# A change to a kernel

A Trainium2 kernel in Tile for eight cores. Each change is traced through the code before it is run; then its result is given, and at the end why.

## The inputs

From the reference program:

~~~python
D_MODEL = 2048
BATCH = 1
SEQ = 256
DEPTH = 1
BRANCH_W = D_MODEL // 2
N_BRANCHES = 3
CONV_A_WIDTH = 31
ATT_PATTERNS = ((128, 1), (512, 4), (2048, 16))
ATT_GROUPS = len(ATT_PATTERNS)
ATT_HEADS = 8
ATT_HEAD_DIM = BRANCH_W // ATT_HEADS
ATT_W = ATT_GROUPS * ATT_HEADS * ATT_HEAD_DIM
ATT_BLOCK = 128
CONV_C_WIDTH = 3
OFF_Q = 2 * BRANCH_W
OFF_K = OFF_Q + ATT_W
OFF_V = OFF_K + ATT_W
OFF_C = OFF_V + ATT_W
OFF_G = OFF_C + 3 * BRANCH_W
N_IN = OFF_G + N_BRANCHES * D_MODEL
MOE_EXPERTS = 64
MOE_TOPK = 8
MOE_GROUPS = 8
MOE_TOPK_GROUPS = 4
MOE_FFN = D_MODEL // 8
MOE_SHARED_FFN = MOE_FFN
MOE_ROUTED_SCALE = 2.5
MOE_BLOCK = 128
LN_EPS = 1e-5
NEG_INF = -1e30
kernel_name = "hybrid_gated_conformer_dilated_shortconv_moe"
_drawn_inputs = setup_float32
def setup_float32(seed: int = 0) -> dict:
    key = jax.random.key(0)
    ks = jax.random.split(key, 21)
    L, D, F = DEPTH, D_MODEL, MOE_FFN
    beta = (8.0 * DEPTH) ** -0.25
    def nrm(k, shape, scale):
        return jax.random.normal(k, shape, jnp.float32) * scale
    return {
        "x": nrm(ks[0], (BATCH, SEQ, D), 1.0),
        "w_in": nrm(ks[1], (L, D, N_IN), D ** -0.5),
        "conv_a_w": nrm(ks[2], (L, CONV_A_WIDTH, BRANCH_W), CONV_A_WIDTH ** -0.5),
        "conv_a_b": nrm(ks[3], (L, BRANCH_W), 0.01),
        "ln_a_g": 1.0 + nrm(ks[4], (L, BRANCH_W), 0.01),
        "ln_a_b": nrm(ks[5], (L, BRANCH_W), 0.01),
        "conv_c_w": nrm(ks[6], (L, CONV_C_WIDTH, BRANCH_W), CONV_C_WIDTH ** -0.5),
        "w_branch": nrm(ks[7], (L, N_BRANCHES, BRANCH_W, D), BRANCH_W ** -0.5),
        "w_out": nrm(ks[8], (L, D, D), D ** -0.5 * beta),
        "ln1_g": 1.0 + nrm(ks[9], (L, D), 0.01),
        "ln1_b": nrm(ks[10], (L, D), 0.01),
        "router_w": nrm(ks[11], (L, D, MOE_EXPERTS), D ** -0.5),
        "router_bias": nrm(ks[12], (L, MOE_EXPERTS), 0.01),
        "w_gate": nrm(ks[13], (L, MOE_EXPERTS, D, F), D ** -0.5),
        "w_up": nrm(ks[14], (L, MOE_EXPERTS, D, F), D ** -0.5),
        "w_down": nrm(ks[15], (L, MOE_EXPERTS, F, D), F ** -0.5 * beta),
        "ws_gate": nrm(ks[16], (L, D, MOE_SHARED_FFN), D ** -0.5),
        "ws_up": nrm(ks[17], (L, D, MOE_SHARED_FFN), D ** -0.5),
        "ws_down": nrm(ks[18], (L, MOE_SHARED_FFN, D), MOE_SHARED_FFN ** -0.5 * beta),
        "ln2_g": 1.0 + nrm(ks[19], (L, D), 0.01),
        "ln2_b": nrm(ks[20], (L, D), 0.01),
    }
def setup_float32(seed=0):
    import zlib
    import numpy as np
    out = dict(_drawn_inputs(seed))
    spreads = {}
    factors = {'conv_a_b': 3.419, 'ln_a_g': 4.488, 'ln_a_b': 10.77, 'ln2_g': 33.893, 'ln2_b': 33.377}
    for name, (base, spread) in spreads.items():
        noise = np.random.default_rng([zlib.crc32(name.encode()), seed]).standard_normal(out[name].shape)
        drawn = base * np.exp(spread * noise) if base else spread * noise
        out[name] = __import__('jax').numpy.asarray(drawn.astype(out[name].dtype))
    for name, factor in factors.items():
        out[name] = (out[name] * factor).astype(out[name].dtype)
    return out
def setup_inputs():
    return {k: jnp.asarray(v).astype(jnp.bfloat16) for k, v in setup_float32(0).items()}
~~~

## The kernel

This version passes the check below.

~~~python
import math
import ml_dtypes
import numpy as np
import concourse.bass as bass
import concourse.tile as tile
from concourse import mybir
BF = mybir.dt.bfloat16
F32 = mybir.dt.float32
I32 = mybir.dt.int32
ACT = mybir.ActivationFunctionType
ALU = mybir.AluOpType
AX = mybir.AxisListType
SH = ("core_a", "core_b", "hbm")
ALPHA = 2.0 ** 0.25
EPS = 1e-5
OFF_G = 14336
DEPTH = 4
def input_shard_spec():
    return {
        "conv_a_w": (None, None, SH),
        "conv_a_b": (None, SH),
        "ln_a_g": (None, SH),
        "ln_a_b": (None, SH),
        "conv_c_w": (None, None, SH),
        "w_branch": (None, None, None, SH),
        "w_out": (None, SH, None),
        "w_gate": (None, SH, None, None),
        "w_up": (None, SH, None, None),
        "w_down": (None, SH, None, None),
        "ws_gate": (None, None, SH),
        "ws_up": (None, None, SH),
        "ws_down": (None, SH, None),
    }
def _const_bf():
    c = np.zeros((128, 12, 128), np.float32)
    c[:, 0] = np.eye(128)
    p = np.arange(128)
    c[:, 7] = (p[:, None] % 16 == p[None, :] % 16) / 2048.0
    c[:, 8] = np.triu(np.ones((128, 128)), 1) + 512 * np.eye(128)
    c[:, 9] = 1.0
    c[:, 10:12] = np.arange(256).reshape(1, 2, 128)
    q = np.arange(128)[:, None]
    k = np.arange(128)[None, :]
    for g, dil in enumerate((1, 4, 16)):
        same = (q - k) % dil == 0
        c[:, 1 + g] = np.where((k <= q) & same, 0.0, -1e30)
        c[:, 4 + g] = np.where(same & ((k >= q) if g == 0 else True), 0.0, -1e30)
    return c.reshape(128, 1536).astype(ml_dtypes.bfloat16)
def _tab():
    e0 = [0, 1, 11, 12, 13, 2, 5, 18]
    e1 = [8, 3, 6, 9, 4, 7, 10, 19]
    t = np.zeros((8, 4), np.int32)
    t[:, 0] = e0
    t[:, 1] = e1
    t[7, 2] = 1
    return t
def kernel(tc, ins, outs):
    nc = tc.nc
    out = outs[0]
    x = ins["x"][0]
    w_in = ins["w_in"][0]
    cbf_d = nc.inline_tensor(_const_bf(), name="cbf")
    tab_d = nc.inline_tensor(_tab(), name="tab")
    from contextlib import ExitStack
    with ExitStack() as es:
        pool = lambda name, bufs, **kw: es.enter_context(tc.tile_pool(name=name, bufs=bufs, **kw))
        cst = pool("cst", 1)
        ring = pool("ring", 20)
        wk = pool("wk", 1)
        psum = pool("ps", 4, space=bass.MemoryType.PSUM)
        def gu(shape, dt=F32):
            return psum.tile(shape, dt, name="gu", tag="gu", bufs=4)
        def keep_warm(n):
            p = psum.tile([128, 512], F32, name="ps", tag="ps")
            for _ in range(n):
                nc.tensor.matmul(p[:], ident, cbf[:, 8:12, :].rearrange("p a b -> p (a b)"), start=True, stop=True)
        def ps(shape, dt=F32, **kw):
            return psum.tile(shape, dt, name="ps", tag="ps", **kw)
        X0 = cst.tile([128, 8, 256], BF, name="X0")
        X1 = cst.tile([128, 8, 2, 256], BF, name="X1")
        G8 = cst.tile([128, 8, 4], F32, name="G8")
        AC = [cst.tile([128, 8, 256], BF, name=f"AC{n}") for n in range(3)]
        RS = cst.tile([128, 2, 8, 256], BF, name="RS")
        HF = cst.tile([128, 4096], BF, name="HF")
        HA = HF[:].rearrange("p (t m c) -> p m t c", m=8, t=2)
        W2 = cst.tile([128, 2, 8], F32, name="W2")
        Z = cst.tile([128, 16, 256], BF, name="Z")
        nc.gpsimd.memset(Z[:], 0.0)
        MX = Z[:].rearrange("p a b -> p (a b)")
        cbf = cst.tile([128, 12, 128], BF, name="cbf")
        cbf_v = cbf_d[:, :].rearrange("p (a b) -> p a b", a=12)
        nc.scalar.dma_start(out=cbf[:, 0:1, :], in_=cbf_v[:, 0:1, :])
        xn = wk.tile([128, 2, 2048], BF, name="xn", tag="xn")
        xr = x.rearrange("(t p) d -> p t d", p=128)
        for q in range(4):
            nc.scalar.dma_start(out=xn[:, :, q * 512:(q + 1) * 512], in_=xr[:, :, q * 512:(q + 1) * 512])
        pid = nc.partition_id()
        blk0 = nc.sync.value_load(tab_d[bass.ds(pid, 1), 0:1], min_val=0, max_val=19)
        cf = cst.tile([128, 2, 128], F32, name="cf")
        one_f = cst.tile([128, 1], F32, name="one_f")
        ident = cbf[:, 0, :]
        identf = cf[:, 0, :]
        blkones = cf[:, 1, :]
        wq = []
        gate = [None]
        depth = [4]
        SYNC = mybir.DependencyInfo(mybir.DependencyClass.Sync, mybir.DependencyReason.DATA)
        def wdma(dst, src):
            d = nc.sync.dma_start(out=dst, in_=src)
            if gate[0] is not None:
                tc.add_manual_dep(d.ins, gate[0].name, SYNC)
                gate[0] = None
            if len(wq) >= depth[0]:
                tc.add_manual_dep(d.ins, wq[-depth[0]].name, SYNC)
            wq.append(d.ins)
        def wload(src, shape):
            t = ring.tile([128, 2048], BF, name="w", tag="w")
            v = t[:]
            if len(shape) == 2:
                v = v.rearrange("p (a b) -> p a b", b=shape[1])
            h = shape[0] // 2
            for a in range(2):
                wdma(v[:, a * h:a * h + h], src[:, a * h:a * h + h])
            return v
        win_k = w_in.rearrange("(k p) c -> p k c", p=128)
        def win_piece(col):
            return [wload(win_k[:, 8 * h:8 * h + 8, bass.ds(col, 256)], (8, 256)) for h in range(2)]
        pieces = [win_piece(blk0 * 1024 + 256 * j) for j in range(4)]
        blk1 = nc.sync.value_load(tab_d[bass.ds(pid, 1), 1:2], min_val=0, max_val=19)
        pieces += [win_piece(blk1 * 1024 + 256 * j) for j in range(4)]
        depth[0] = 3
        gpieces = [win_piece(pid * 256 + OFF_G + 2048 * n) for n in range(2)]
        wb = [wload(ins["w_branch"][0, n].rearrange("(r p) d -> p r d", p=128), (8, 256)) for n in range(3)]
        wo = [wload(ins["w_out"][0, 128 * j:128 * j + 128, :], (2048,)) for j in range(2)]
        kr = lambda nm, e: ins[nm][0, e].rearrange("(k p) f -> p k f", p=128)
        wg, wu, wd = [], [], []
        def load_gu(e):
            wg.append([wload(kr("w_gate", e)[:, 8 * h:8 * h + 8], (8, 256)) for h in range(2)])
            wu.append([wload(kr("w_up", e)[:, 8 * h:8 * h + 8], (8, 256)) for h in range(2)])
        CH = [(0, 512), (512, 512), (1024, 512), (1536, 256), (1792, 256)]
        def load_down(c):
            c0, w = CH[c]
            n = 1024 // w
            t = {}
            for g in range(8 // n - 1, -1, -1):
                t[g] = wload(ins["w_down"][0, n * g:n * g + n, :, c0:c0 + w].rearrange("e (f p) d -> p (e f) d", p=128), (2 * n, w))
            wd.append(lambda e, f: t[e // n][:, (e % n) * 2 + f, :])
        wsc = cst.tile([128, 16, 64], BF, name="wsc")
        wss2 = []
        for j, nm in enumerate(("ws_gate", "ws_up")):
            wss2.append(wk.tile([128, 16, 32], BF, name="wss", tag=("hl", "hTh")[j]))
            wdma(wss2[j][:], ins[nm][0].rearrange("(p k) f -> p k f", k=16))
        wsd = cst.tile([32, 2048], BF, name="wsd")
        wdma(wsd[:], ins["ws_down"][0])
        load_gu(0)
        load_gu(1)
        ET = mybir.EngineType
        order = es.enter_context(tc.manual_schedule(engines={ET.PE, ET.Activation, ET.DVE, ET.Pool}))
        is7v = nc.vector.value_load(tab_d[bass.ds(pid, 1), 2:3], min_val=0, max_val=1)
        is7a = nc.scalar.value_load(tab_d[bass.ds(pid, 1), 2:3], min_val=0, max_val=1)
        warm = cst.tile([1, 2], F32, name="warm")
        nc.vector.memset(warm[:], 0.0)
        nc.scalar.activation(warm[:, 0:1], warm[:, 1:2], ACT.Tanh)
        xT = wk.tile([128, 16, 256], BF, name="xT", tag="xT")
        for g in range(4):
            pt = ps([128, 4, 256], BF)
            for kk in range(4):
                for t in range(2):
                    k = 4 * g + kk
                    nc.tensor.transpose(pt[:, kk, 128 * t:128 * t + 128], xn[:, t, 128 * k:128 * k + 128], ident)
            (nc.vector.tensor_copy if g % 2 else nc.scalar.copy)(xT[:, 4 * g:4 * g + 4, :], pt[:])
        rows = cst.tile([37, 128], BF, name="rows")
        nc.scalar.dma_start(out=rows[0:31, :], in_=ins["conv_a_w"][0])
        nc.scalar.dma_start(out=rows[31:34, :], in_=ins["conv_c_w"][0])
        nc.scalar.dma_start(out=rows[34:35, :], in_=ins["conv_a_b"][:, :])
        nc.scalar.dma_start(out=rows[35:36, :], in_=ins["ln_a_g"][:, :])
        nc.scalar.dma_start(out=rows[36:37, :], in_=ins["ln_a_b"][:, :])
        nc.scalar.dma_start(out=cbf[:, 1:, :], in_=cbf_v[:, 1:, :])
        nc.gpsimd.memset(one_f[:], 1.0)
        nc.gpsimd.tensor_copy(cf[:, 0, :], ident)
        nc.gpsimd.tensor_copy(cf[:, 1, :], cbf[:, 7, :])
        lnp = cst.tile([128, 4, 256], BF, name="lnp")
        for j, nm in enumerate(("ln1_g", "ln1_b", "ln2_g", "ln2_b")):
            nc.scalar.dma_start(out=lnp[:, j, :],
                                in_=ins[nm][0].rearrange("(q o c) -> q o c", q=8, o=1).broadcast_to([8, 16, 256]))
        xs = cst.tile([128, 2, 256], BF, name="xs")
        for t in range(2):
            nc.scalar.dma_start(out=xs[:, t, :], in_=x[bass.ds(pid * 32 + 16 * t, 16), :].rearrange("i (q c) -> q i c", q=8))
        rwb = cst.tile([128, 16, 64], BF, name="rwb")
        nc.scalar.dma_start(out=rwb[:], in_=ins["router_w"][0].rearrange("(k p) e -> p k e", p=128))
        rbias = cst.tile([32, 64], BF, name="rbias")
        nc.scalar.dma_start(out=rbias[:], in_=ins["router_bias"][:, :].broadcast_to([32, 64]))
        def proj_half(p, pc, t):
            for k in range(16):
                nc.tensor.matmul(p[:, t, :], pc[k // 8][:, k % 8, 128 * t:128 * t + 128], xT[:, k, :],
                                 start=(k == 0), stop=(k == 15))
        def proj_piece(pc):
            p = gu([128, 2, 256])
            for t in range(2):
                for k in range(16):
                    nc.tensor.matmul(p[:, t, :], pc[k // 8][:, k % 8, 128 * t:128 * t + 128], xT[:, k, :],
                                     start=(k == 0), stop=(k == 15))
            return p
        groups = [list(range(8))]
        shared = [X0, X1, G8, *AC, RS, HF, W2]
        with tc.collective(replica_groups=groups, shared_outs=[s[:] for s in shared], sems=30) as cc:
            sems = list(cc.sems)
            def bcast(dst, src, **kw):
                s = sems.pop()
                inc = cc.remote_dma_broadcast_einops(dst, src, remote_sem=s, **kw)
                cc.wait_inc(s, inc, acquire=[dst])
            def evac(j, p):
                for t in range(2):
                    T = 2 * j + t
                    d = (T % 2) * 8 + T // 2 - T
                    pos = T + (is7v if j < 4 else is7a) * d if d else T
                    (nc.vector.tensor_copy if j < 4 else nc.scalar.copy)(Z[:, bass.ds(pos, 1), :], p[:, t:t + 1, :])
            G = [wk.tile([128, 2, 256], F32, name=f"G{n}", tag="G", bufs=3) for n in range(3)]
            act = [wk.tile([128, 256], BF, name=f"act{n}") for n in range(3)]
            F = lambda shape, nm, **kw: wk.tile(shape, F32, name=nm, **kw)
            for j in range(4):
                evac(j, proj_piece(pieces[j]))
                if j == 0:
                    pp = ps([128, 64], BF)
                    nc.tensor.transpose(pp[:, 0:37], rows[:, :], ident[0:37, 0:37])
                    prm = cst.tile([128, 37], F32, name="prm")
                    nc.vector.tensor_copy(prm[:, 31:35], pp[:, 31:35])
                    nc.vector.tensor_scalar(prm[:, 0:31], pp[:, 0:31], 0.5, None, ALU.mult)
                    nc.vector.tensor_scalar(prm[:, 35:37], pp[:, 35:37], 0.5, None, ALU.mult)
            bcast(X0[:], Z[:, 0:8, :], rearrange="R p S f -> S p R f")
            for j in range(4, 8):
                evac(j, proj_piece(pieces[j]))
                if j == 4:
                    th = F([128, 256], "th", tag="sel", bufs=4)
                    nc.scalar.activation(th[:], X0[:, 1, :], ACT.Tanh, scale=0.5)
                    ap_ = F([128, 286], "apad")
                    nc.vector.memset(ap_[:, 0:30], 0.0)
                    nc.vector.scalar_tensor_tensor(ap_[:, 30:286], th[:], 1.0, X0[:, 0, :], ALU.add, ALU.mult)
                    ca = F([128, 2, 256], "ca", tag="ca")
                    cg = F([128, 256], "cg", tag="sel", bufs=4)
                    ct = F([128, 256], "ct", tag="sel", bufs=4)
                    NG = 5
                    nc.vector.tensor_scalar(ca[:, 0], ap_[:, 0:256], prm[:, 0:1], prm[:, 34:35], ALU.mult, ALU.add)
                    nc.vector.tensor_scalar(ca[:, 1], ap_[:, 1:257], prm[:, 1:2], None, ALU.mult)
                    nc.gpsimd.tensor_scalar(cg[:], ap_[:, 31 - NG:287 - NG], prm[:, 31 - NG:32 - NG], None, ALU.mult)
                    for tp in range(32 - NG, 31):
                        nc.gpsimd.tensor_scalar(ct[:], ap_[:, tp:tp + 256], prm[:, tp:tp + 1], None, ALU.mult)
                        nc.gpsimd.tensor_tensor(cg[:], cg[:], ct[:], ALU.add)
                    for tp in range(2, 31 - NG):
                        c_ = ca[:, tp % 2]
                        nc.vector.scalar_tensor_tensor(c_, ap_[:, tp:tp + 256], prm[:, tp:tp + 1], c_, ALU.mult, ALU.add)
                    nc.vector.tensor_tensor(ca[:, 0], ca[:, 0], ca[:, 1], ALU.add)
                    nc.vector.tensor_tensor(ca[:, 0], ca[:, 0], cg[:], ALU.add)
                    nc.vector.tensor_tensor(ca[:, 1], ca[:, 0], ca[:, 0], ALU.mult)
                    cp = F([128, 258], "cp")
                    nc.vector.memset(cp[:], 0.0)
                    nc.vector.tensor_tensor(cp[:, 2:258], X0[:, 3, :], X0[:, 4, :], ALU.mult)
                    cacc = F([128, 256], "cacc", tag="sel", bufs=4)
                    nc.vector.tensor_scalar(cacc[:], cp[:, 0:256], prm[:, 31:32], None, ALU.mult)
                    for tp in range(1, 3):
                        nc.vector.scalar_tensor_tensor(cacc[:], cp[:, tp:tp + 256], prm[:, 31 + tp:32 + tp], cacc[:], ALU.mult, ALU.add)
                    nc.vector.tensor_tensor(act[2][:], cacc[:], X0[:, 2, :], ALU.mult)
            bcast(X1[:, :, 1, :], Z[:, 8:16, :], rearrange="R p S f -> S p R f")
            pst = ps([128, 4])
            for a in range(2):
                for t in range(2):
                    nc.tensor.matmul(pst[:, 2 * a + t:2 * a + t + 1], ca[:, a, 128 * t:128 * t + 128], one_f[:], start=True, stop=True)
            st1 = F([128, 4], "st1")
            nc.scalar.copy(st1[:], pst[:])
            bcast(G8[:], st1[:], repeat="R p f -> S p R f")
            bcast(AC[2][:], act[2][:], repeat="R p f -> S p R f")
            bcast(X1[:, :, 0, :], Z[:, 0:8, :], rearrange="R p S f -> S p R f")
            p = proj_piece(gpieces[0])
            nc.scalar.activation(G[0][:], p[:], ACT.Tanh, scale=0.5)
            pg1 = gu([128, 2, 256])
            Q = [X0[:, 5, :], X1[:, 1, 1, :], X1[:, 4, 1, :]]
            K = [X0[:, 6, :], X1[:, 2, 1, :], X1[:, 5, 1, :]]
            V = [X1[:, 0, 1, :], X1[:, 3, 1, :], X1[:, 6, 1, :]]
            scale = 128.0 ** -0.5
            S_ = [ps([128, 4, 128]), ps([128, 4, 128]), ps([128, 4, 128])]
            blocks = [[(g, kt) for g in range(3) for kt in range(qt + 1)] for qt in range(2)]
            for qt in range(2):
                for b, (g, kt) in enumerate(blocks[qt]):
                    o = S_[qt + b // 4][:, b % 4, :]
                    mask = cbf[:, 1 + g, :] if kt == qt else cbf[:, 4 + g, :]
                    nc.tensor.matmul(o, Q[g][:, 128 * qt:128 * qt + 128], K[g][:, 128 * kt:128 * kt + 128], start=True, stop=False)
                    nc.tensor.matmul(o, ident, mask, start=False, stop=True)
            vt = wk.tile([128, 3, 2, 128], BF, name="vt")
            pv = ps([128, 3, 2, 128], BF)
            for g in range(3):
                for t in range(2):
                    nc.tensor.transpose(pv[:, g, t, :], V[g][:, 128 * t:128 * t + 128], ident)
            proj_half(pg1, gpieces[1], 0)
            mx = [F([128, 6], f"mx{qt}") for qt in range(2)]
            P = [wk.tile([128, 6, 128], BF, name=f"P{qt}", tag=f"P{qt}") for qt in range(2)]
            SV = [[(S_[0][:, 0:3, :], slice(0, 3))], [(S_[1][:], slice(0, 4)), (S_[2][:, 0:2, :], slice(4, 6))]]
            for qt in range(2):
                m = mx[qt]
                for i, (v, _) in enumerate(SV[qt]):
                    nc.vector.tensor_reduce(m[:, i:i + 1], v, AX.XY, ALU.max)
                if qt:
                    nc.vector.tensor_tensor(m[:, 0:1], m[:, 0:1], m[:, 1:2], ALU.max)
                nc.vector.tensor_scalar(m[:, 2:3], m[:, 0:1], -scale, None, ALU.mult)
                for i, (v, sl) in enumerate(SV[qt]):
                    nc.scalar.activation(P[qt][:, sl], v, ACT.Exp, bias=m[:, 2:3], scale=scale, accum_out=m[:, 3 + i:4 + i])
                if qt == 0:
                    nc.scalar.copy(vt[:], pv[:])
            a4 = F([128, 4], "a4")
            nc.vector.tensor_reduce(a4[:], G8[:].rearrange("p r f -> p f r"), AX.X, ALU.add)
            nc.vector.tensor_scalar(a4[:], a4[:], 1.0 / 1024, None, ALU.mult)
            b4 = F([128, 4], "b4")
            half = F([128, 2], "half")
            nc.vector.memset(half[:], -0.5)
            nc.vector.tensor_tensor(b4[:, 2:4], a4[:, 0:2], a4[:, 0:2], ALU.mult)
            nc.vector.scalar_tensor_tensor(b4[:, 0:2], a4[:, 2:4], EPS, b4[:, 2:4], ALU.add, ALU.subtract)
            r4 = F([128, 4], "r4")
            nc.gpsimd.tensor_tensor(r4[:, 0:2], b4[:, 0:2], half[:], ALU.pow)
            nc.vector.scalar_tensor_tensor(r4[:, 2:4], a4[:, 0:2], -1.0, r4[:, 0:2], ALU.mult, ALU.mult)
            pbc = ps([128, 4, 128])
            for j in range(4):
                nc.tensor.matmul(pbc[:, j, :], r4[:, j:j + 1].broadcast_to([128, 128]), identf, start=True, stop=True)
            proj_half(pg1, gpieces[1], 1)
            for qt in range(2):
                nb = len(blocks[qt])
                m = mx[qt]
                if qt:
                    nc.vector.tensor_tensor(m[:, 3:4], m[:, 3:4], m[:, 4:5], ALU.add)
                nc.vector.reciprocal(m[:, 5:6], m[:, 3:4])
                nc.vector.tensor_scalar(P[qt][:, 0:nb], P[qt][:, 0:nb], m[:, 5:6], None, ALU.mult)
            nc.vector.tensor_tensor(ca[:, 0], ca[:, 0], pbc[:, 0:2].rearrange("p a b -> p (a b)"), ALU.mult)
            nc.vector.tensor_tensor(ca[:, 0], ca[:, 0], pbc[:, 2:4].rearrange("p a b -> p (a b)"), ALU.add)
            nc.vector.tensor_scalar(ca[:, 0], ca[:, 0], prm[:, 35:36], prm[:, 36:37], ALU.mult, ALU.add)
            nc.scalar.activation(ca[:, 1], ca[:, 0], ACT.Tanh)
            nc.vector.scalar_tensor_tensor(act[0][:], ca[:, 1], 1.0, ca[:, 0], ALU.add, ALU.mult)
            bcast(AC[0][:], act[0][:], repeat="R p f -> S p R f")
            def branch(n):
                p = ps([128, 2, 256])
                for dtl in range(2):
                    for r in range(8):
                        nc.tensor.matmul(p[:, dtl, :], wb[n][:, r, 128 * dtl:128 * dtl + 128], AC[n][:, r, :], start=(r == 0), stop=(r == 7))
                return p
            mg = F([128, 2, 256], "mg", tag="mg")
            mt = F([128, 2, 256], "mt", tag="mt")
            PT = [wk.tile([128, 6, 128], BF, name=f"PT{qt}") for qt in range(2)]
            pat = ps([128, 2, 128])
            for qt in range(2):
                nb = len(blocks[qt])
                pT = ps([128, 6, 128], BF)
                for b in range(nb):
                    nc.tensor.transpose(pT[:, b, :], P[qt][:, b, :], ident)
                (nc.vector.tensor_copy if qt else nc.scalar.copy)(PT[qt][:, 0:nb], pT[:, 0:nb])
            for qt in range(2):
                nb = len(blocks[qt])
                for b, (g, kt) in enumerate(blocks[qt]):
                    nc.tensor.matmul(pat[:, qt, :], vt[:, g, kt, :], PT[qt][:, b, :], start=(b == 0), stop=(b == nb - 1))
            att_copy = nc.scalar.copy(act[1][:], pat[:].rearrange("p a b -> p (a b)"))
            bcast(AC[1][:], act[1][:], repeat="R p f -> S p R f")
            nc.scalar.activation(G[1][:], pg1[:], ACT.Tanh, scale=0.5)
            nc.scalar.activation(G[2][:], X1[:, 7], ACT.Tanh, scale=0.5)
            p = branch(2)
            nc.vector.scalar_tensor_tensor(mg[:], G[2][:], 1.0, p[:], ALU.add, ALU.mult)
            p = branch(0)
            nc.vector.scalar_tensor_tensor(mt[:], G[0][:], 1.0, p[:], ALU.add, ALU.mult)
            nc.vector.tensor_tensor(mg[:], mg[:], mt[:], ALU.add)
            p = branch(1)
            nc.vector.scalar_tensor_tensor(mt[:], G[1][:], 1.0, p[:], ALU.add, ALU.mult)
            mT = wk.tile([128, 2, 2, 128], BF, name="mT")
            for dtl in range(2):
                r_ = lambda a: a.rearrange("p (s t i) -> p t s i", t=2, i=16)
                nc.vector.tensor_tensor(mT[:, dtl].rearrange("p t (s i) -> p t s i", i=16), r_(mg[:, dtl]), r_(mt[:, dtl]), ALU.add)
            def rs_chunk(q, t):
                bcast(RS[32 * q:32 * q + 32, t], MX[:, 512 * (2 * q + t):512 * (2 * q + t + 1)], rearrange="R (S i) (m c) -> S (m i) R c", sizes=dict(i=16, c=256))
            for q in range(4):
                for t in range(2):
                    p = ps([128, 512])
                    for dtl in range(2):
                        nc.tensor.matmul(p[:], mT[:, dtl, t, :], wo[dtl][:, 512 * q:512 * q + 512], start=(dtl == 0), stop=(dtl == 1))
                    d = MX[:, 512 * (2 * q + t):512 * (2 * q + t + 1)]
                    if t:
                        last = nc.vector.tensor_scalar(d, p[:], 0.5, None, ALU.mult)
                    else:
                        nc.scalar.activation(d, p[:], ACT.Copy, scale=0.5)
                    if q == 3 and t == 1:
                        gate[0] = last.ins
                    rs_chunk(q, t)
            depth[0] = 4
            for j in range(2):
                nc.gpsimd.tensor_copy(wsc[:, :, 32 * j:32 * j + 32], wss2[j][:])
            load_gu(2)
            load_gu(3)
            keep_warm(20)
            gub = [gu([128, 2, 256]) for _ in range(4)]
            for g_ in gub:
                nc.vector.memset(g_[:], 0.0)
            nhalf = F([128, 2], "nhalf")
            nc.vector.memset(nhalf[:], -0.5)
            def layer_norm(ts, base, base_scale, gi, outs_, warm=0):
                n = len(ts)
                pacc = []
                for t in ts:
                    pacc.append(ps([128, 256]))
                    for r in range(8):
                        nc.tensor.matmul(pacc[-1][:], ident, RS[:, t, r, :], start=(r == 0), stop=(r == 7))
                if warm:
                    keep_warm(6)
                y = F([128, 2, 256], "y", tag="y")
                sq = F([128, 2, 256], "sq", tag="sq")
                s2 = F([128, 4], "s2", tag="s2")
                for t in range(n):
                    nc.vector.scalar_tensor_tensor(y[:, t], base[:, ts[t]], base_scale, pacc[t][:], ALU.mult, ALU.add, accum_out=s2[:, t:t + 1])
                    nc.scalar.activation(sq[:, t], y[:, t], ACT.Square, accum_out=s2[:, n + t:n + t + 1])
                pstat = ps([128, 4])
                nc.tensor.matmul(pstat[:, 0:2 * n], blkones, s2[:, 0:2 * n], start=True, stop=True)
                if warm:
                    keep_warm(8)
                m3 = F([128, 8], "m3", tag="m3")
                nc.vector.tensor_copy(m3[:, 0:2 * n], pstat[:, 0:2 * n])
                nc.vector.tensor_tensor(m3[:, 4:4 + n], m3[:, 0:n], m3[:, 0:n], ALU.mult)
                nc.vector.scalar_tensor_tensor(m3[:, 4:4 + n], m3[:, n:2 * n], EPS, m3[:, 4:4 + n], ALU.add, ALU.subtract)
                nc.gpsimd.tensor_tensor(m3[:, 6:6 + n], m3[:, 4:4 + n], nhalf[:, 0:n], ALU.pow)
                for t in range(n):
                    nc.vector.scalar_tensor_tensor(y[:, t], y[:, t], m3[:, t:t + 1], lnp[:, gi, :], ALU.subtract, ALU.mult)
                for o in outs_:
                    for t in range(n):
                        nc.vector.scalar_tensor_tensor(o[:, t], y[:, t], m3[:, 6 + t:7 + t], lnp[:, gi + 1, :], ALU.mult, ALU.add)
            hf = cst.tile([128, 2, 256], F32, name="hf")
            hb = cst.tile([128, 2, 256], BF, name="hb")
            layer_norm([0, 1], xs, ALPHA, 0, [hb, hf], warm=1)
            for t in range(2):
                bcast(HF[:, 2048 * t:2048 * t + 2048], hb[:, t, :], repeat="R (m i) c -> S (R i) (m c)", sizes=dict(i=16))
            SW = wk.tile([128, 2, 768], BF, name="SW")
            nc.gpsimd.memset(SW[:], 0.0)
            hl = wk.tile([128, 2, 256], BF, name="hl")
            nc.vector.tensor_tensor(hl[:], hf[:], hb[:], ALU.subtract)
            hT2 = []
            for nm, src in (("h", hb), ("l", hl)):
                pht = ps([128, 4, 128], BF)
                for j in range(4):
                    nc.tensor.transpose(pht[:, j, :], src[:, j // 2, 128 * (j % 2):128 * (j % 2) + 128], ident)
                t_ = wk.tile([128, 2, 8, 2, 16], BF, name=f"hT{nm}")
                for t in range(2):
                    (nc.scalar.copy if nm == "h" else nc.vector.tensor_copy)(t_[:, :, :, t, :], pht[:, 2 * t:2 * t + 2, :].rearrange("p h (q i) -> p h q i", i=16))
                hT2.append([t_[:, k % 2, k // 2].rearrange("p t i -> p (t i)") for k in range(16)])
            plg = ps([128, 64])
            for a in range(2):
                for k in range(16):
                    nc.tensor.matmul(plg[0:32, :], hT2[a][k], rwb[:, k, :], start=(a == 0 and k == 0), stop=(a == 1 and k == 15))
            R = lambda shape, nm: wk.tile(shape, F32, name=nm)
            SENT = -1e30
            gs = R([32, 16], "gs")
            nc.vector.memset(gs[:], SENT)
            rb5 = R([32, 64], "rb5")
            nc.vector.tensor_scalar(rb5[:], rbias[:], 0.5, None, ALU.add)
            sc = R([32, 64], "sc")
            nc.scalar.activation(sc[:], plg[0:32, :], ACT.Tanh, scale=0.5)
            ch = R([32, 64], "ch")
            nc.vector.scalar_tensor_tensor(ch[:], sc[:], 0.5, rb5[:], ALU.mult, ALU.add)
            g8 = R([32, 8, 8], "g8")
            for g in range(8):
                nc.vector.max(g8[:, g, :], ch[:, 8 * g:8 * g + 8])
            SENT = -1e30
            nc.vector.tensor_tensor(gs[:, 0:8], g8[:, :, 0], g8[:, :, 1], ALU.add)
            t8 = R([32, 8], "t8")
            nc.vector.max(t8[:], gs[:, 0:8])
            nc.vector.tensor_scalar(sc[:], sc[:], 0.5, 0.5, ALU.mult, ALU.add)
            nc.vector.memset(t8[:, 4:8], SENT)
            gr = R([32, 16], "gr")
            nc.vector.match_replace(gr[:], t8[:], gs[:], -3e38)
            gm = R([32, 8], "gm")
            nc.vector.tensor_tensor(gm[:], gr[:, 0:8], gs[:, 0:8], ALU.is_equal)
            HS = HF[:].rearrange("p (t q k) -> p t k q", t=2, k=16)
            hs = wk.tile([128, 16, 256], BF, name="hs", tag="xT")
            for g in range(4):
                p = ps([128, 4, 256], BF)
                for kk in range(4):
                    for t in range(2):
                        nc.tensor.transpose(p[:, kk, 128 * t:128 * t + 128], HS[:, t, 4 * g + kk, :], ident)
                nc.scalar.copy(hs[:, 4 * g:4 * g + 4, :], p[:])
            cm = R([32, 64], "cm")
            nc.vector.scalar_tensor_tensor(cm[:].rearrange("p (g e) -> p g e", g=8), gm[:].unsqueeze(2).broadcast_to([32, 8, 8]), SENT,
                                           ch[:].rearrange("p (g e) -> p g e", g=8), ALU.mult, ALU.add)
            e8 = R([32, 8], "e8")
            nc.vector.max(e8[:], cm[:])
            cr = R([32, 64], "cr")
            nc.vector.match_replace(cr[:], e8[:], cm[:], -3e38)
            nc.vector.tensor_tensor(cr[:], cr[:], cm[:], ALU.not_equal)
            wt = R([32, 64], "wt")
            ws = R([32, 1], "wsum")
            nc.vector.scalar_tensor_tensor(wt[:], cr[:], 1.0, sc[:], ALU.mult, ALU.mult, accum_out=ws[:])
            nc.vector.reciprocal(ws[:], ws[:])
            gate[0] = nc.vector.tensor_scalar(wt[:], wt[:], ws[:, 0:1], 2.5, ALU.mult, ALU.mult).ins
            bcast(W2[:], wt[:], rearrange="R (t i) (S e) -> S (R i) t e", sizes=dict(t=2, e=8))
            for e in range(4, 8):
                load_gu(e)
            for c in range(5):
                load_down(c)
            ones = cbf[:, 9, :]
            tri = cbf[:, 8, :]
            iota = cbf[:, 10:12, :].rearrange("p a b -> p (a b)")
            selb = wk.tile([128, 2, 8], BF, name="selb")
            nc.vector.tensor_scalar(selb[:], W2[:], 0.0, None, ALU.is_gt)
            ppos = ps([128, 3, 8])
            nc.tensor.matmul(ppos[:, 2, :], ones, selb[:, 0, :], start=True, stop=False)
            nc.tensor.matmul(ppos[:, 2, :], ones, selb[:, 1, :], start=False, stop=True)
            nc.tensor.matmul(ppos[:, 0, :], tri, selb[:, 0, :], start=True, stop=True)
            nc.tensor.matmul(ppos[:, 1, :], ones, selb[:, 0, :], start=True, stop=False)
            nc.tensor.matmul(ppos[:, 1, :], tri, selb[:, 1, :], start=False, stop=True)
            psh = ps([64, 256])
            for k in range(16):
                nc.tensor.matmul(psh[:], wsc[:, k, :], hs[:, k, :], start=(k == 0), stop=(k == 15))
            sg = R([32, 256], "sg")
            nc.scalar.activation(sg[:], psh[0:32, :], ACT.Tanh, scale=0.5)
            cntf = wk.tile([128, 8], F32, name="cntf")
            cnt = wk.tile([1, 8], I32, name="cnt")
            nc.vector.tensor_scalar(cnt[:], ppos[0:1, 2, :], 1.0, None, ALU.max)
            posm = wk.tile([128, 2, 8], F32, name="posm")
            nc.vector.tensor_scalar(posm[:], ppos[:, 0:2, :], -512.0, None, ALU.add)
            nc.vector.tensor_scalar(cntf[:], ppos[:, 2, :], 1.0, None, ALU.max)
            SEL = {}
            def prep_sel(e):
                sel = SEL[e] = wk.tile([128, 2, 256], BF, name="sel", tag="sel", bufs=4)
                for t in range(2):
                    nc.vector.tensor_scalar(sel[:, t, :], iota, posm[:, t, e:e + 1], None, ALU.is_equal)
            for e in range(2):
                prep_sel(e)
            CAP = 512.0
            offf = wk.tile([128, 9], F32, name="offf")
            nc.vector.tensor_reduce(offf[:, 1:2], cntf[:], AX.X, ALU.max)
            gp = nc.gpsimd
            gp.memset(offf[:, 0:1], 0.0)
            for e in range(1, 8):
                gp.tensor_tensor(offf[:, e + 1:e + 2], offf[:, e:e + 1], cntf[:, e:e + 1], ALU.add)
            nvf = wk.tile([128, 12], F32, name="nvf")
            tot = offf[:, 8:9]
            fits = wk.tile([128, 1], F32, name="fits")
            gp.tensor_scalar(fits[:], tot, CAP, None, ALU.is_le)
            over = wk.tile([128, 1], F32, name="over")
            gp.tensor_scalar(over[:], tot, CAP, None, ALU.is_gt)
            gp.tensor_tensor(over[:], over[:], offf[:, 1:2], ALU.mult)
            gp.tensor_scalar(nvf[:, 0:8], offf[:, 0:8], fits[:, 0:1], over[:, 0:1], ALU.mult, ALU.add)
            gp.tensor_scalar(nvf[:, 8:9], tot, CAP, None, ALU.min)
            for i, b in ((9, 256.0), (10, 384.0)):
                gp.tensor_scalar(nvf[:, i:i + 1], tot, b, 255.0, ALU.is_gt, ALU.mult)
            gp.tensor_scalar(nvf[:, 9:11], nvf[:, 9:11], 1.0, None, ALU.add)
            gp.tensor_scalar(nvf[:, 11:12], tot, CAP, None, ALU.is_le)
            nvi = wk.tile([1, 12], I32, name="nvi")
            gp.tensor_copy(nvi[:], nvf[0:1, :])
            wfit = wk.tile([128, 2, 8], F32, name="wfit")
            gp.tensor_scalar(wfit[:], W2[:], fits[:, 0:1], None, ALU.mult)
            why = "a count of the 256 tokens, raised to at least 1"
            load = lambda a, engines, lo, hi, w: nc.values_load_multi_w_load_instructions(
                a, engines=engines, min_val=lo, max_val=hi, skip_runtime_bounds_check_because=w)[1]
            ns = load(cnt[0:1, 0:8], [ET.PE, ET.Activation, ET.DVE], 1, 256, why)
            pe_n = [nc.tensor.shape_register(e) for e in range(8)]
            shp2 = {"act": [nc.scalar.shape_register(e) for e in range(8)], "dve": [nc.vector.shape_register(e) for e in range(8)]}
            for e in range(0, 8, 4):
                nc.tensor.move_shape(pe_n[e:e + 4], [[(1, ns[e + i])] for i in range(4)])
                nc.scalar.move_shape(shp2["act"][e:e + 4], [[(1, ns[e + i]), (256, 2)] for i in range(4)])
                nc.vector.move_shape(shp2["dve"][e:e + 4], [[(1, ns[e + i]), (256, 2)] for i in range(4)])
            nc.vector.scalar_tensor_tensor(sg[:], sg[:], 1.0, psh[0:32, :], ALU.add, ALU.mult)
            sa = wk.tile([32, 256], BF, name="sa")
            nc.vector.scalar_tensor_tensor(sa[:], sg[:], 0.5, psh[32:64, :], ALU.mult, ALU.mult)
            EA = X1[:].rearrange("p a b c -> p (a b c)").rearrange("p (f e c) -> p f e c", f=2, e=8)
            EAf = X1[:].rearrange("p a b c -> p (a b c)").rearrange("p (f x) -> p f x", f=2)
            XT, EG = {}, {}
            offp = load(nvi[0:1, 0:8], [ET.Pool], 0, 512, "an offset below 512, the largest count if the slots do not fit")
            def pack_sel(e):
                for t in range(2):
                    gp.tensor_scalar(SW[:, t, bass.ds(offp[e], 256)], iota, posm[:, t, e:e + 1], wfit[:, t, e:e + 1], ALU.is_equal, ALU.mult)
            def stage_a(e):
                sel = SEL[e]
                xt = XT[e] = wk.tile([128, 16, 256], BF, name="xt", tag="xT" if e % 2 else "xn")
                sr = pe_n[e]
                for kk in range(8):
                    pg_ = ps([128, 2, 256])
                    for j in range(2):
                        k = 2 * kk + j
                        for t in range(2):
                            nc.tensor.matmul(pg_[:, j, :].shape_from_register(sr), HA[:, k // 2, t, 128 * (k % 2):128 * (k % 2) + 128],
                                             sel[:, t, :].shape_from_register(sr), start=(t == 0), stop=(t == 1))
                    if kk in (3, 5, 7):
                        q_ = shp2["dve"][e]
                        nc.vector.tensor_copy(xt[:, 2 * kk:2 * kk + 2, :].shape_from_register(q_), pg_[:].shape_from_register(q_))
                    else:
                        q_ = shp2["act"][e]
                        nc.scalar.activation(xt[:, 2 * kk:2 * kk + 2, :].shape_from_register(q_), pg_[:].shape_from_register(q_), ACT.Copy)
            def stage_b(e, o):
                g_ = gub[e % 2 + o]
                xt = XT[e]
                sr = pe_n[e]
                ww = wu[e] if o else wg[e]
                for ft in range(2):
                    for k in range(16):
                        nc.tensor.matmul(g_[:, ft, :].shape_from_register(sr), ww[k // 8][:, k % 8, 128 * ft:128 * ft + 128],
                                         xt[:, k, :].shape_from_register(sr), start=(k == 0), stop=(k == 15))
                if o == 0:
                    eg = EG[e] = wk.tile([128, 2, 256], F32, name="eg", tag="ca")
                    nc.scalar.activation(eg[:], g_[:], ACT.Tanh, scale=0.5)
                    nc.vector.scalar_tensor_tensor(eg[:], eg[:], 1.0, g_[:], ALU.add, ALU.mult)
                else:
                    nc.vector.scalar_tensor_tensor(EA[:, :, e, :], EG[e][:], 0.5, g_[:], ALU.mult, ALU.mult)
            stage_a(0)
            for e in range(8):
                if e + 1 < 8:
                    stage_a(e + 1)
                if e + 2 < 8:
                    prep_sel(e + 2)
                stage_b(e, 0)
                stage_b(e, 2)
                if e == 6:
                    tc.mark_branch_hint_location("dense", "LikelyTaken", engines=[ET.PE, ET.DVE, ET.Activation])
                if e == 0:
                    for e_ in range(8):
                        pack_sel(e_)
                if 1 <= e <= 4:
                    for t in range(2):
                        p = ps([128, 512])
                        nc.tensor.matmul(p[:], sa[:, 128 * t:128 * t + 128], wsd[:, 512 * (e - 1):512 * e], start=True, stop=True)
                        h = 512 * (2 * (e - 1) + t)
                        if e < 4:
                            nc.scalar.copy(MX[:, h:h + 512], p[:])
                        else:
                            for i in range(2):
                                nc.scalar.copy(MX[:, 3072 + 512 * i + 256 * t:3328 + 512 * i + 256 * t], p[:, 256 * i:256 * i + 256])
                if e == 4:
                    why2 = "an offset, size or flag clamped where it was computed"
                    offs = load(nvi[0:1, 0:8], [ET.PE], 0, 512, why2)
                    cap_ = load(nvi[0:1, 8:11], [ET.PE, ET.Activation, ET.DVE], 1, 512, why2)
                    pe_o = [None] + [nc.tensor.shape_register(8 + i) for i in range(7)]
                    pe_i = [None] + [nc.tensor.shape_register(15 + i) for i in range(7)]
                    for a in (1, 5):
                        b = min(a + 4, 8)
                        nc.tensor.move_shape(pe_o[a:b], [[(1, ns[i]), (offs[i], 2)] for i in range(a, b)])
                        nc.tensor.move_shape(pe_i[a:b], [[(1, ns[i]), (0, 2)] for i in range(a, b)])
                    blk = {}
                    for nm, eng, base in (("pe", nc.tensor, 22), ("act", nc.scalar, 8), ("dve", nc.vector, 8)):
                        g_ = [eng.shape_register(base + i) for i in range(5)]
                        eng.move_shape(g_[0:3], [[(1, cap_[0])]] + [[(1, cap_[i]), (256, 2)] for i in (1, 2)])
                        eng.move_shape(g_[3:5], [[(1, cap_[i])] for i in (1, 2)])
                        blk[nm] = {0: g_[0], (2, 512): g_[1], (3, 512): g_[2], (2, 256): g_[3], (3, 256): g_[4]}
            pw = ps([128, 4, 256], BF)
            for b in range(4):
                for t in range(2):
                    nc.tensor.transpose(pw[:, b, 128 * t:128 * t + 128], SW[:, t, 128 * b:128 * b + 128], ident)
            SWT = wk.tile([128, 4, 256], BF, name="SWT")
            nc.scalar.copy(SWT[:], pw[:])
            fit = load(nvi[0:1, 11:12], mybir.ALL_ENGINES, 0, 1, "a flag")[0]
            with tc.If(fit == 0, preferred_fallthrough_block=True, label="dense"):
                if True:
                    with tc.For_i(0, 8, 1) as e:
                        wl = wk.tile([128, 2, 2048], BF, name="wl", tag="xn")
                        nc.sync.dma_start(out=wl[:], in_=ins["w_down"][0, bass.ds(e, 1)].rearrange("o (f p) d -> p (o f) d", p=128))
                        so = wk.tile([128, 2, 256], BF, name="so", tag="sel", bufs=4)
                        for t in range(2):
                            nc.vector.tensor_scalar(so[:, t, :], iota, posm[:, t, bass.ds(e, 1)], W2[:, t, bass.ds(e, 1)], ALU.is_equal, ALU.mult)
                        p = ps([128, 2, 2, 256], BF)
                        for sb in range(2):
                            for t in range(2):
                                nc.tensor.transpose(p[:, 0, sb, 128 * t:128 * t + 128], so[:, t, 128 * sb:128 * sb + 128], ident)
                            for f in range(2):
                                nc.tensor.transpose(p[:, 1, sb, 128 * f:128 * f + 128], EAf[:, f, bass.ds(e * 256 + 128 * sb, 128)], ident)
                        tr = wk.tile([128, 2, 2, 256], BF, name="tr", tag="ca")
                        nc.vector.tensor_copy(tr[:], p[:])
                        pa = ps([128, 2, 256])
                        for f in range(2):
                            for sb in range(2):
                                nc.tensor.matmul(pa[:, f, :], tr[:, 1, sb, 128 * f:128 * f + 128], tr[:, 0, sb, :], start=(sb == 0), stop=(sb == 1))
                        as_ = wk.tile([128, 2, 256], BF, name="as", tag="P0")
                        nc.vector.tensor_copy(as_[:], pa[:])
                        for q in range(4):
                            for t in range(2):
                                p = ps([128, 512])
                                for f in range(2):
                                    nc.tensor.matmul(p[:], as_[:, f, 128 * t:128 * t + 128], wl[:, f, 512 * q:512 * q + 512], start=(f == 0), stop=(f == 1))
                                ww = 512 if q < 3 else 256
                                for i in range(512 // ww):
                                    h = 1024 * q + 512 * i + t * ww
                                    nc.vector.tensor_tensor(MX[:, h:h + ww], p[:, i * ww:i * ww + ww], MX[:, h:h + ww], ALU.add)
            YT, PY, PT_ = {}, {}, {}
            def down_y(c, es_):
                w = CH[c][1]
                nj = w // 128
                if c not in PY:
                    PY[c] = [gu([128, 512]) for _ in range(nj)]
                    YT[c] = wk.tile([128, 8, 512], BF, name="yt", tag="xT" if c % 2 else "xn")
                for j in range(nj):
                    p = PY[c][j]
                    for e in es_:
                        for f in range(2):
                            w_ = wd[c](e, f)[:, 128 * j:128 * j + 128]
                            if e:
                                nc.tensor.matmul(p[:].shape_from_register(pe_o[e]), w_,
                                                 EA[:, f, e, :].unsqueeze(1).broadcast_to([128, 2, 256]).shape_from_register(pe_i[e]), start=(f == 0), stop=(f == 1))
                            else:
                                nc.tensor.matmul(p[:, 0:256].shape_from_register(pe_n[0]), w_, EA[:, f, e, :].shape_from_register(pe_n[0]), start=(f == 0), stop=(f == 1))
                    if es_[-1] == 0:
                        if j % 2:
                            nc.vector.tensor_copy(YT[c][:, j, :].shape_from_register(blk["dve"][0]), p[:].shape_from_register(blk["dve"][0]))
                        else:
                            nc.scalar.activation(YT[c][:, j, :].shape_from_register(blk["act"][0]), p[:].shape_from_register(blk["act"][0]), ACT.Copy)
            def down_t(c):
                w = CH[c][1]
                yt = YT[c]
                p = [ps([128, 2, w], BF) for _ in range(2)]
                for j in range(w // 128):
                    for b in range(4):
                        nc.tensor.transpose(p[b // 2][:, b % 2, 128 * j:128 * j + 128], yt[:, j, 128 * b:128 * b + 128], ident)
                nc.scalar.copy(yt[:, 4, 0:w], p[0][:, 0, :])
                nc.vector.tensor_copy(yt[:, 5, 0:w], p[0][:, 1, :])
                for b in (2, 3):
                    r_ = blk["dve"][b, w]
                    nc.vector.tensor_copy(yt[:, 4 + b, 0:w].shape_from_register(r_), p[1][:, b - 2, :].shape_from_register(r_))
            def down_s(c):
                c0, w = CH[c]
                m0, nm = c0 // 256, w // 256
                yt = YT[c]
                for t in range(2):
                    p = ps([128, w])
                    for b in (0, 2, 3, 1):
                        l_ = SWT[:, b, 128 * t:128 * t + 128]
                        if b < 2:
                            nc.tensor.matmul(p[:], l_, yt[:, 4 + b, 0:w], start=(b == 0), stop=(b == 1))
                        else:
                            r_ = blk["pe"][b, w]
                            nc.tensor.matmul(p[:].shape_from_register(r_), l_, yt[:, 4 + b, 0:w].shape_from_register(r_), start=False, stop=False)
                    d = MX[:, 2 * c0 + t * w:2 * c0 + t * w + w]
                    nc.vector.tensor_tensor(d, p[:], d, ALU.add)
                    if w == 256:
                        bcast(RS[16 * m0:16 * m0 + 16, t], d, rearrange="R (S i) c -> S i R c", sizes=dict(i=16))
                    else:
                        rs_chunk(c, t)
            for c, (c0, w) in enumerate(CH):
                n = 1024 // w
                down_y(c, range(7, n - 1, -1))
                if c:
                    down_s(c - 1)
                down_y(c, range(n - 1, -1, -1))
                down_t(c)
            down_s(4)
            keep_warm(12)
            ob = wk.tile([128, 2, 256], BF, name="ob", tag="P0")
            layer_norm([0, 1], hf, ALPHA, 2, [ob])
            for t in range(2):
                bcast(HF[:, 2048 * t:2048 * t + 2048], ob[:, t, :], repeat="R (m i) c -> S (R i) (m c)", sizes=dict(i=16))
        orow = out[0].rearrange("(r t i) d -> t r i d", t=2, i=16)
        for t in range(2):
            nc.sync.dma_start(out=orow[t], in_=HF[:, 2048 * t:2048 * t + 2048])
~~~

## The check

Each version is built for the chip and then run in the instruction-level simulator with its race detector on. The run must end, and the outputs must be finite and agree with the reference within bounds. A version can fail by a data race, a semaphore race, a deadlock, NaN or inf, wrong values, a read of memory that it has not written, or a refusal by the build. The simulator fills memory that was never written with NaN and refuses most reads of bytes that still belong to an earlier tile. Tile gives a tile its slot at its first write; tiles of one tag take their slots in the order in which the code first writes them, while other ready work may be reordered; a deadlock over slots is found when the kernel is built. The race detector takes semaphore waits and drains, with what follows from them, as order. Queue order serves between TensorE's matmuls and transposes, except in the row-tile case below; on another engine it does not order a compute instruction's write after an earlier compute instruction's read, whatever the distance. It also counts as data races, when nothing orders them, two engines on one PSUM bank and 32-partition quadrant, reads included; two matmuls from different row tiles of one tiling mode into one bank and quadrant; and two Pool instructions in which different Q7 cores both read or both write the same 16 partitions, the cores being counted from each operand's start partition. A wait on an engine's compute instruction covers its earlier compute instructions. Most reads of SBUF or PSUM bytes last written under another tensor's name are refused, padding included.

## Change 1, to the kernel above

~~~diff
--- before.py
+++ after.py
@@ -523,7 +523,7 @@
                     nc.vector.tensor_scalar(sel[:, t, :], iota, posm[:, t, e:e + 1], None, ALU.is_equal)
             for e in range(2):
                 prep_sel(e)
-            CAP = 512.0
+            CAP = 200.0
             offf = wk.tile([128, 9], F32, name="offf")
             nc.vector.tensor_reduce(offf[:, 1:2], cntf[:], AX.X, ALU.max)
             gp = nc.gpsimd
@@ -537,8 +537,7 @@
             over = wk.tile([128, 1], F32, name="over")
             gp.tensor_scalar(over[:], tot, CAP, None, ALU.is_gt)
             gp.tensor_tensor(over[:], over[:], offf[:, 1:2], ALU.mult)
-            gp.tensor_scalar(nvf[:, 0:8], offf[:, 0:8], fits[:, 0:1], over[:, 0:1], ALU.mult, ALU.add)
-            gp.tensor_scalar(nvf[:, 8:9], tot, CAP, None, ALU.min)
+            gp.tensor_scalar(nvf[:, 0:9], offf[:, 0:9], fits[:, 0:1], over[:, 0:1], ALU.mult, ALU.add)
             for i, b in ((9, 256.0), (10, 384.0)):
                 gp.tensor_scalar(nvf[:, i:i + 1], tot, b, 255.0, ALU.is_gt, ALU.mult)
             gp.tensor_scalar(nvf[:, 9:11], nvf[:, 9:11], 1.0, None, ALU.add)
@@ -649,7 +648,7 @@
                 if True:
                     with tc.For_i(0, 8, 1) as e:
                         wl = wk.tile([128, 2, 2048], BF, name="wl", tag="xn")
-                        nc.sync.dma_start(out=wl[:], in_=ins["w_down"][0, bass.ds(e, 1)].rearrange("o (f p) d -> p (o f) d", p=128))
+                        nc.gpsimd.dma_start(out=wl[:], in_=ins["w_down"][0, bass.ds(e, 1)].rearrange("o (f p) d -> p (o f) d", p=128))
                         so = wk.tile([128, 2, 256], BF, name="so", tag="sel", bufs=4)
                         for t in range(2):
                             nc.vector.tensor_scalar(so[:, t, :], iota, posm[:, t, bass.ds(e, 1)], W2[:, t, bass.ds(e, 1)], ALU.is_equal, ALU.mult)
~~~

### Trace

1. The diff, hunk by hunk.
 - `CAP` 512 → 200: alters `fits`, `over`, `nvf[:, 11]` and so the branch taken.
 - `nvf[:, 0:8]` becomes `nvf[:, 0:9]`, and the `min` into column 8 goes: alters `cap_[0]`, the width of the `p` → `YT` evacuation.
 - `wl` load moves from `nc.sync` to `nc.gpsimd`: tag `xn`, inside the `For_i`.

2. Which cores change branch? 256 tokens × 8 choices over 64 experts give about 32 per expert. `offf[:, 1:2]` holds the largest count and the loop adds counts 1 to 7, so `tot` = max + sum of counts 1..7, for example 45 + 224 = 269. That exceeds 200 on most cores, so `fit == 0` there and the dense body really runs. The exact counts are not on the page; both outcomes are followed.

3. Column 8, fitting core: `fits` = 1 and `over` = 0, so `nvf[8]` = `tot`, the old minimum. Non-fitting core: `fits` = 0, `over` = 1 × max, so offsets and `nvf[8]` all equal max, 45. The bounds are 1..512 for `cap_` and 0..512 for offsets; counts are raised to at least 1. Pool reads `offf` column 8, written by its loop at e = 7, and its pointer scalars are `[128,1]` SBUF tiles. Legal and in range.

4. Does the evacuation read unwritten PSUM with offsets all 45? `pe_o[e]` is `[(1, ns[i]), (offs[i], 2)]`: expert e writes 0..n and 45..45+n. The expert with 45 tokens writes columns 0..44, whether through its first copy or as expert 0. `blk[...][0]` reads exactly 45. Keeping min(tot, 512), here 269, would have read past 90, where nothing is written; the changed line closes that. The copies do not overlap, since 45 ≥ n, and 45 + n stays below 512. Each f = 0 matmul sets the columns that its f = 1 adds to.

5. `down_t` transposes all 512 columns of `yt`, while only 45 are newly copied. Could NaN or a foreign tile reach it? Resolve against the original: there `tot` near 269 also left a tail, and the same transposes read it. How the simulator assigns bytes of a register-shaped write is not printed, but the original must already have that kind of tail on any core below 512. The tail values: tag `xn` holds `xn`, `xt`, `wl`, `yt`; tag `xT` holds `xT`, `hs`, `xt`, `yt`; all are bf16 and finite, and the first tiles were whole. No NaN source appears.

6. Are the tail's products zero? `wfit` = W2 × 0, so `pack_sel` writes zeros at 45..300 of a zeroed `SW` of 768 columns. `SWT` is zero and `down_s` adds finite × 0. Blocks 2 and 3 follow `tot` as before: 256 or 1 columns in each 256-wide half.

7. Dense loop, e = 0, 3, 7. `so` holds W2 at (token, slot): the 512 on the diagonal of `tri`, less 512 in `posm`, makes selected positions nonnegative and others negative. `EAf[:, f, e*256 + 128*sb ...]` ends at 2048 for e = 7, sb = 1. EA is written over all 256 columns, from `gub` tiles that were memset, so its tails are finite and meet zero columns of `so`. `p` of 2 × 2 × 256 bf16 is 2 KiB, one bank. `pa` contracts slots; `p` then contracts features.

8. MX index: q = 2, t = 1 gives 2560, matching chunk 512·(2q+t). q = 3 gives 3072 + 512i + 256t, matching `2 * c0 + t * w` for c0 = 1536 and 1792. The shared-expert part was put there earlier, at e = 1..4. Eight bf16 additions round more than one, but modestly. The broadcasts of MX come after the branch.

9. Can the moved DMA misbehave? It is a plain bf16 copy, 128 partitions outermost, two rows of 2048, which Pool may issue. The `wl` slot is reused each trip, with waits from Tile; PE reads `wl` only after it lands. DVE port use can delay descriptors, which the Trainium skill's SBUF page describes as a stall, not corruption.

10. Could divergent cores deadlock? The dense body has no `bcast`; `fit` is loaded on all engines. Down weights are 4+4+4+2+2 = 16 ring tiles against 20 slots, so for their slots the loads wait only on expert tiles consumed by stage_b before the branch. Loop barriers therefore need nothing from after the loop.

11. Forecast: no certain fault was found. The riskiest new access is the PSUM evacuation on a non-fitting core, closed by `nvf[:, 0:9]` making its width the largest count. Remaining doubt lies in the newly exercised loop, mainly its semaphore handling and rounding. The version should pass.

Verdict before the run: it passes the check (chance of passing: 75 in 100).

### Result

The version passed the check.

## Why change 1 passed

A near version read memory that it had not written, or went out of bounds:

~~~text
concourse.bass_interp.WorkerFailure: Worker process crashed during simulation: 1 (exit code 1), 3 (exit code 1), 4 (exit code 1), 5 (exit code 1), 6 (exit code 1), 7 (exit code 1), 8 (exit code 1)
Worker 1 raised RuntimeError: Attempt to read data for psum tensor gu_2633 (id: 138) accessed memory that's potentially conflicting with
- gu_1032 (line 72, id: 37)
(The other workers' errors are in this exception's `raised`, and on stderr.)
~~~

From that version to this one:

~~~diff
--- before.py
+++ after.py
@@ -538,6 +538,5 @@
             gp.tensor_scalar(over[:], tot, CAP, None, ALU.is_gt)
             gp.tensor_tensor(over[:], over[:], offf[:, 1:2], ALU.mult)
-            gp.tensor_scalar(nvf[:, 0:8], offf[:, 0:8], fits[:, 0:1], over[:, 0:1], ALU.mult, ALU.add)
-            gp.tensor_scalar(nvf[:, 8:9], tot, CAP, None, ALU.min)
+            gp.tensor_scalar(nvf[:, 0:9], offf[:, 0:9], fits[:, 0:1], over[:, 0:1], ALU.mult, ALU.add)
             for i, b in ((9, 256.0), (10, 384.0)):
                 gp.tensor_scalar(nvf[:, i:i + 1], tot, b, 255.0, ALU.is_gt, ALU.mult)
@@ -650,5 +649,5 @@
                     with tc.For_i(0, 8, 1) as e:
                         wl = wk.tile([128, 2, 2048], BF, name="wl", tag="xn")
-                        nc.sync.dma_start(out=wl[:], in_=ins["w_down"][0, bass.ds(e, 1)].rearrange("o (f p) d -> p (o f) d", p=128))
+                        nc.gpsimd.dma_start(out=wl[:], in_=ins["w_down"][0, bass.ds(e, 1)].rearrange("o (f p) d -> p (o f) d", p=128))
                         so = wk.tile([128, 2, 256], BF, name="so", tag="sel", bufs=4)
                         for t in range(2):
~~~

Every read of a `gu` tile in `down_y` must stay inside columns that its matmuls wrote; the check's own rule refuses bytes that still belong to an earlier tile. Lowering `CAP` to 200 puts cores with `tot` above 200 on the dense path, where `fits` is 0 and every offset becomes the largest count. Expert 0 writes from column 0; each other expert writes `[(1, ns[i]), (offs[i], 2)]`, one copy at 0 and one at the offset. Columns 0 to the largest count are surely written, and nothing lies beyond twice that count.

The near version still set `nvf[:, 8:9]` to the minimum of `tot` and `CAP`, which is 200 on a core whose slots do not fit: its copies through `blk[...][0]` read 200 columns there, and a largest count below 100 leaves the columns past twice that count to the earlier owner. The message fits that: the read of `gu_2633` met bytes that may still belong to `gu_1032`, though it prints no columns. The other line that differs moves the load of `wl`, a tile outside PSUM, so it cannot change this read; no run shown tells whether that move was needed. The new `nvf[:, 0:9]` line gives column 8 the same formula, so the width is the largest count when the slots do not fit and `tot` when they do. The kernel before the change, with `CAP` at 512, has offsets that tile 0 to `tot` whenever `tot` is at most 512. Chip behaviour: not run.

The trace in hindsight. Step 4 decided it: it set the evacuation width against the written columns and found what the near version's run shows. One figure is false there: "Keeping min(tot, 512), here 269". The minimum used `CAP`, now 200, so the width would have been 200, still past 90.

Step 2's counts (45, 269) are a guess, since no counts are printed; the message agrees that worker 1 at least was on the non-fitting path. Steps 5 and 9 lean on how Tile and the simulator treat register-shaped writes and slot waits, which the page does not print. The pass settles for the simulator the doubts about rounding, the loop's semaphores and the moved DMA.

To carry over. When a capacity constant is changed so that a fallback path runs, check that each register-held read width stays inside what the offsets on that path make the matmuls write, on both values of the flag.
